# A change to a kernel

A Trainium2 kernel in Tile. Each change is traced through the code before it is run; then its result is given, and at the end why.

## The inputs

From the reference program:

~~~python
D_MODEL = 1024
BATCH = 1
SEQ = 256
DEPTH = 2
D_MIX = D_MODEL
D_LRU = 3 * D_MODEL // 8
D_RET = 3 * D_MODEL // 8
D_SSM = D_MIX - D_LRU - D_RET
LRU_HEADS = 6
LRU_BLOCK = D_LRU // LRU_HEADS
CONV_WIDTH = 4
LRU_C = 8.0
RET_HEADS = 6
RET_HEAD_DIM = D_RET // RET_HEADS
RET_CHUNK = 128
ROPE_BASE = 10000.0
SSM_GROUP = 16
SSM_GROUPS = D_SSM // SSM_GROUP
SSM_STATE = 64
D_FF = ((8 * D_MODEL // 3 + 255) // 256) * 256
N_IN = 2 * D_LRU + 4 * D_RET + D_SSM
SPLITS = (D_LRU, 2 * D_LRU, 2 * D_LRU + D_RET, 2 * D_LRU + 2 * D_RET,
          2 * D_LRU + 3 * D_RET, 2 * D_LRU + 4 * D_RET)
N_MOD = 9
DEEPNORM_ALPHA = (2.0 * DEPTH) ** 0.25
DEEPNORM_BETA = (8.0 * DEPTH) ** -0.25
MACARON_HALF = 0.5
LN_EPS = 1e-5
kernel_name = "hymba_style_lru_retention_s5_macaron_deepnorm"
F32 = jnp.float32
~~~

The reference program's inputs, by name, type and shape:

~~~text
x: float32 [1, 256, 1024]
c: float32 [1, 1024]
positions: int32 [1, 256]
ada_w: float32 [2, 1024, 9216]
ada_b: float32 [2, 9216]
ln_g: float32 [2, 3, 1024]
ln_b: float32 [2, 3, 1024]
ffn1_w1: float32 [2, 1024, 2816]
ffn1_w3: float32 [2, 1024, 2816]
ffn1_w2: float32 [2, 2816, 1024]
mix_w_in: float32 [2, 1024, 2560]
conv_w: float32 [2, 4, 384]
conv_b: float32 [2, 384]
lru_wa: float32 [2, 6, 64, 64]
lru_ba: float32 [2, 384]
lru_wx: float32 [2, 6, 64, 64]
lru_bx: float32 [2, 384]
lru_lam: float32 [2, 384]
ret_gn_g: float32 [2, 384]
ret_gn_b: float32 [2, 384]
ssm_lam_re: float32 [2, 16, 64]
ssm_lam_im: float32 [2, 16, 64]
ssm_log_step: float32 [2, 16]
ssm_b_re: float32 [2, 16, 64, 16]
ssm_b_im: float32 [2, 16, 64, 16]
ssm_c_re: float32 [2, 16, 16, 64]
ssm_c_im: float32 [2, 16, 16, 64]
ssm_d: float32 [2, 256]
ssm_w_glu: float32 [2, 256, 256]
ssm_b_glu: float32 [2, 256]
mix_w_out: float32 [2, 1024, 1024]
ffn2_w1: float32 [2, 1024, 2816]
ffn2_w3: float32 [2, 1024, 2816]
ffn2_w2: float32 [2, 2816, 1024]
~~~

## The kernel

This version passes the check below. Parts that the changes do not touch are left out, as marked.

~~~python
import bisect
import heapq
import math
from contextlib import ExitStack
import concourse.bass as bass
import concourse.tile as tile
from concourse import mybir
from concourse._compat import with_exitstack
F32 = mybir.dt.float32
F32R = mybir.dt.float32r
I32 = mybir.dt.int32
AF = mybir.ActivationFunctionType
ALU = mybir.AluOpType
PSUM = bass.MemoryType.PSUM
L, D, T, FF = 2, 1024, 256, 2816
KD = D // 128
# ... lines 17 to 25 left out
def _cw_parts():
    import numpy as np
    parts, rest = [], TWO_PI
    for _ in range(3):
        m, e = math.frexp(rest)
        p = math.floor(m * 2 ** 11) / 2 ** 11 * 2.0 ** e
        parts.append(p)
        rest -= p
    parts.append(float(np.float32(rest)))
    return parts
CW = _cw_parts()
def _consts():
# ... lines 38 to 44 left out
    c[:, C_MASK:C_QD] = (m[:, [0, 2, 4, 1, 3, 5]] * DH ** -0.5).reshape(128, H * CH)
    qd = np.exp(lg[:, None] * (i + 1.0)[None, :])
    for h in range(H):
        c[(h % 2) * 64:(h % 2) * 64 + 64, C_QD + (h // 2) * 128:C_QD + (h // 2) * 128 + 128] = qd[h]
    c[:, C_KD:C_INV] = (np.exp(lg[None, :] * (CH - 1 - i)[:, None]) * DH ** -0.5)
    half = DH // 2
    c[:, C_INV:C_END] = (10000.0 ** (-(np.arange(half, dtype=np.float32) / np.float32(half)).astype(np.float64)))[None, :]
# ... lines 52 to 57 stand in the diff
            f0 = 512
            if l == 0 and i == 1:
                f0 = 1024
                for n in range(4):
# ... lines 62 to 77 stand in the diff
    for b in _blocks():
        at[tuple(b)] = n
        n += sum((r1 - r0) * (c1 - c0) for _, _, r0, r1, c0, c1 in b)
    return at, n
def _pack(inputs):
    import numpy as np
    at, n = _packed()
    buf = np.empty(n, np.float32)
    for b, o in at.items():
        parts = []
        for nm, l, r0, r1, c0, c1 in b:
            v = np.asarray(inputs[nm])[l, r0:r1, c0:c1]
            parts.append(v.reshape(-1, 128, c1 - c0).transpose(1, 0, 2).reshape(128, -1))
# ... lines 91 to 100 stand in the diff
SMB = 6
LAST_PARTS = [(0, 512), (512, 1024)]
G2 = 6
S2 = 8
SETTINGS = [(7900, 5800)]
E_PE, E_ACT, E_DVE, E_POOL, E_SPQ = range(5)
# ... lines 107 to 112 left out
class Op:
    __slots__ = ("i", "eng", "calls", "dur", "deps", "succ", "tiles", "banks", "func", "prio", "start", "end",
# ... lines 115 to 125 left out
class VT:
# ... lines 127 to 132 left out
    def rearrange(self, *a, **k):
        return self._do("rearrange", *a, **k)
    def bitcast(self, *a):
        return self._do("bitcast", *a)
# ... lines 137 to 139 left out
    def shape(self):
        return self.ap_.shape
# ... lines 142 to 149 left out
class Access:
    __slots__ = ("op", "w", "p0", "p1", "lo", "hi", "iv")
def region(ap):
# ... lines 153 to 155 left out
    for n in list(tile.shape)[1:]:
        row *= n
    p0, f0 = divmod(ap.offset, row)
    p1 = p0 + dims[0][1]
# ... lines 160 to 163 left out
    for s, n in free:
# ... lines 165 to 168 left out
        else:
            rest.append((s, n))
# ... lines 171 to 174 left out
    if tot <= 64:
        for s, n in rest:
            ivs = [b + s * i for b in ivs for i in range(n)]
        ivs = sorted((f0 + b, f0 + b + run) for b in ivs)
    else:
        hi = run + sum(s * (n - 1) for s, n in rest)
        ivs = [(f0, f0 + hi)]
    return p0, p1, ivs
def overlap(x, p0, p1, lo, hi, iv):
# ... lines 184 to 199 left out
class Scheduler:
# ... lines 201 to 207 left out
    def tag(self, pool, name, shape, dt, bufs):
        n = 1
        for x in shape[1:]:
            n *= x
        slots = [pool.tile([128, n], dt, name=f"{name}_slot{i}") for i in range(bufs)]
        g = self.tags[name] = {"bufs": bufs, "n": 0, "used": 0, "slots": slots}
        def tile(shape, nm, d=None):
            key = f"{name}:{g['n']}:{nm}"
            self.tile_info[key] = {"tag": name, "idx": g["n"], "left": 0, "slot": None}
            g["n"] += 1
            v = VT(key, slots[0], ())
            w = 1
            for x in shape[1:]:
                w *= x
            v = v[:shape[0], :w]
            if d is not None and d != dt:
                v = v.bitcast(d)
            if len(shape) > 2:
                names = [f"d{i}" for i in range(len(shape) - 1)]
                v = v.rearrange(f"p ({' '.join(names)}) -> p {' '.join(names)}", **dict(zip(names[1:], shape[2:])))
            return v
        return tile
    def wrap(self, idx, eng):
        sch = self
# ... lines 232 to 236 left out
    def either(self, *engines):
        sch = self
        names = {"copy": {E_ACT: "copy", E_DVE: "tensor_copy"}}
# ... lines 240 to 247 left out
    def fused(self):
        sch = self
# ... lines 250 to 257 left out
    def add(self, eng, m, real, a, k, alts=()):
        if self.fusing and self.cur is not None:
            op, first = self.cur, False
        else:
            op, first = Op(), True
# ... lines 263 to 294 left out
        for x, w in accs:
# ... lines 296 to 305 left out
            p0, p1, iv = region(x)
            lo, hi = iv[0][0], max(b for _, b in iv)
# ... lines 308 to 314 left out
            if bass.MemoryType.PSUM in sp:
                op.banks.add(nm)
                p0, p1, iv = 0, 128, [(0, 512)]
                lo, hi = 0, 512
# ... lines 319 to 353 left out
    def cost(self, eng, m, a, k, out, ins, n, fs, scal, psum, op):
        if eng == E_SPQ:
# ... lines 356 to 360 left out
            src = ins[0].ap_ if isinstance(ins[0], VT) else ins[0]
            return 635 if bass.MemoryType.DRAM not in str(src.space) or len(src.shape) != len(out.shape) else 460
        if eng == E_PE:
# ... lines 364 to 366 left out
            cols = fs
# ... lines 368 to 433 left out
    def run(self, span, slack):
# ... lines 435 to 451 left out
        cols = {}
# ... lines 453 to 480 left out
        def known(x):
            op = ops[x]
            for nm in op.tiles:
                ti = info[nm]
                if ti["tag"]:
                    if ti["slot"] is None:
                        waiting[ti["tag"]].append((x, nm))
# ... lines 488 to 505 left out
        while done < n:
# ... lines 507 to 555 left out
            if e == E_PE:
                tk = int(s / TICK)
                if cols.get(tk - 1, 0) < 3060:
                    d *= 2
                e0 = s
                while True:
                    e1 = min((int(e0 / TICK) + 1) * TICK, s + d)
                    cols[int(e0 / TICK)] = cols.get(int(e0 / TICK), 0) + op.nbytes * (e1 - e0) / d
# ... lines 564 to 578 left out
            order.append(x)
            done += 1
            for y in op.succ:
                lat = LATS[e][ops[y].eng]
# ... lines 583 to 596 left out
    def snapshot(self):
        return ([(o.eng, o.dur, o.start, o.end) for o in self.ops], list(self.order),
                {nm: (ti["slot"], ti.get("prev", -1)) for nm, ti in self.tile_info.items() if ti["tag"]})
    def restore(self, snap):
        per, self.order, slots = snap
        for o, (e, d, s, f) in zip(self.ops, per):
            o.eng, o.dur, o.start, o.end = e, d, s, f
            if o.alts:
                o.calls[0] = (o.alts[e][0],) + o.calls[0][1:]
        for nm, (sl, pv) in slots.items():
# ... lines 607 to 621 left out
    def emit(self):
        for x in sorted(self.order, key=lambda x: self.ops[x].start):
            for real, a, k in self.ops[x].calls:
                real(*[self.place(v) for v in a], **{n: self.place(v) for n, v in k.items()})
# ... lines 626 to 631 left out
def trunk_kernel(ctx: ExitStack, tc: tile.TileContext, a: dict, cst: bass.AP, out: bass.AP):
    nc = tc.nc
    sch = Scheduler()
    V, S, G, PE, SP = [sch.wrap(i, e) for i, e in ((2, nc.vector), (1, nc.scalar), (3, nc.gpsimd), (0, nc.tensor), (4, nc.sync))]
    VG = GV = V
    SV = sch.either((1, nc.scalar), (2, nc.vector))
# ... lines 638 to 644 stand in the diff
    s2_tile = sch.tag(cp, "s2", [128, 512], F32, S2)
    g2_tile = sch.tag(cp, "g2", [128, 512], F32R, G2)
    sm_tile = sch.tag(cp, "sm", [128, 128], F32, SMB)
    ti_tile = sch.tag(cp, "ti", [128, 24], F32, 10)
    r_tile = sch.tag(pp, "r", [128, 512], F32, 8)
    def t4(shape, name, dt=F32):
        return s4_tile(shape, name, dt)
    def t2(shape, name, dt=F32):
        return s2_tile(shape, name, dt)
    def small(shape, name):
        return sm_tile(shape, name)
    def tiny(shape, name):
        return ti_tile(shape, name)
    def bank(name):
        return r_tile([128, 512], name)
    class acc2:
        def __init__(self, name):
            self.h = [bank(f"{name}_{i}") for i in range(2)]
# ... lines 663 to 666 left out
    cs = cp.tile([128, C_END], F32, name="cs")
    ident = cs[:, C_ID:C_ID + 128]
    cond = {n: cp.tile([128, KD * n], F32, name=f"cond{n}") for n in (1, 2, 4)}
    condrep = cp.tile([128, KD, 32], F32, name="condrep")
    hpi = cp.tile([128, 1], F32, name="hpi")
    mhalf = cp.tile([128, 6], F32, name="mhalf")
    PT = cp.tile([128, L, 128], F32, name="PT")
    abT = cp.tile([128, L, 72], F32, name="abT")
    x_res = cp.tile([128, 2, D], F32, name="x_res")
    xTh = cp.tile([128, KD, 2, 128], F32R, name="xTh")
    xTl = cp.tile([128, KD, 2, 128], F32R, name="xTl")
    modFM = cp.tile([128, L, 12, KD], F32, name="modFM")
    SB = cp.tile([128, L, 3, 2, KD], F32, name="SB")
    rc = cp.tile([128, 2, 32], F32, name="rc")
    rs = cp.tile([128, 2, 2, 32], F32, name="rs")
    sp8 = cp.tile([128, 2, L, 3], F32, name="sp8")
    ssmq = cp.tile([128, L, 8, 3], F32, name="ssmq")
    cs8 = cp.tile([128, 2, L, 8, 8], F32, name="cs8")
    gates = cp.tile([128, 2, 3, 128], F32, name="gates")
    glu = cp.tile([128, 2, 256], F32, name="glu")
    gn = cp.tile([128, 2, 384], F32, name="gn")
    B3 = cp.tile([128, 2, 8, 128], F32R, name="B3")
    CT = cp.tile([128, 3, 8, 2, 16], F32, name="CT")
# ... lines 690 to 692 left out
    def reduce_turns(x, k, u):
        V.tensor_scalar(k, x, 1.0 / (TWO_PI * u), MAGIC, op0=ALU.mult, op1=ALU.add)
        V.tensor_scalar(k, k, MAGIC, None, op0=ALU.subtract)
# ... lines 696 to 698 left out
        V.tensor_scalar(x, x, PI_IN, -PI_IN, op0=ALU.min, op1=ALU.max)
    def cosine(dst, tmp, x):
        S.activation(tmp, x, AF.Abs)
        S.activation(dst, tmp, AF.Sin, bias=hpi, scale=-1.0)
    def flat(x):
        return x.rearrange("p a b -> p (a b)")
# ... lines 705 to 716 stand in the diff
            S.copy(hi, raw)
            if low is not None:
                SP.dma_start(flat(lo).bitcast(F32), low)
                self.halves[i] = (hi, lo)
                return
            w = shape[1]
            for j in range(0, shape[1], w):
                VG.tensor_tensor(lo[:, j:j + w], raw[:, j:j + w], hi[:, j:j + w].bitcast(F32), op=ALU.subtract)
            self.halves[i] = (hi, lo)
        def at(self, k, c=slice(None)):
            if self.by_cols:
                i = c.start * 2 // self.nf
                c = slice(c.start - i * self.nf // 2, c.stop - i * self.nf // 2)
            else:
                i, k = divmod(k, self.nk // 2)
            return [x[:, k, c] for x in self.halves[i]]
    where, _ = _packed()
# ... lines 734 to 750 stand in the diff
            SP.dma_start(dr, flat(p.halves[i][1]).bitcast(F32))
            lows[w, r0, c0, i] = dr
    MIX_IN = [(768, 0), (1024, 0), (2304, 1), (1280, 0), (0, 1), (256, 1), (512, 1), (1536, 0), (1792, 0), (2048, 0)]
    def ahead(l, cols, rows):
        out = [lambda c=c, b=b: split_ahead(("mix_w_in", l), 0, D, c, c + 256, b) for c, b in MIX_IN if c in cols]
        return out + [lambda r=r: split_ahead(("mix_w_out", l), r, r + 256, 0, D, False) for r in rows]
    class Background:
        def __init__(self, items=(), slots=1):
            self.items, self.rate, self.due = list(items), len(items) / slots, 0.0
        def step(self):
            self.due += self.rate
            while self.items and self.due >= 1.0 - 1e-9:
                self.items.pop(0)()
                self.due -= 1.0
        def flush(self):
            while self.items:
                self.items.pop(0)()
    def mm3(o, lh, ll, rh, rl, start, stop):
        PE.matmul(o, lh, rh, start=start, stop=False)
        PE.matmul(o, lh, rl, start=False, stop=False)
        PE.matmul(o, ll, rh, start=False, stop=stop)
    def cond_columns(n):
        rows, w = KD * n, 128 // n
        cr = small([rows, w], f"cr{n}")
        SP.dma_start(cr, a["c"].rearrange("b (k p) -> (b k) p", p=w))
        th = small([rows, w], f"ct{n}")
        S.activation(th, cr, AF.Tanh, scale=0.5)
        V.scalar_tensor_tensor(out=th, in0=th, scalar=1.0, in1=cr, op0=ALU.add, op1=ALU.mult)
        rp = small([rows, w, n], f"cv{n}")
        V.tensor_scalar(rp, th.rearrange("r (w o) -> r w o", o=1).to_broadcast([rows, w, n]), 0.5, None, op0=ALU.mult)
        pt = bank(f"ptc{n}")
        PE.transpose(pt[:, 0:rows], rp.rearrange("r w n -> r (w n)"), ident[0:rows, 0:rows])
        S.copy(cond[n], pt[:, 0:rows])
    def add_cond(acc, raw, ck, first, on_v):
        if first:
            S.activation(acc, raw, AF.Identity, scale=ck)
        elif on_v:
            V.scalar_tensor_tensor(out=acc, in0=raw, scalar=ck, in1=acc, op0=ALU.mult, op1=ALU.add)
        else:
            S.activation(raw, raw, AF.Identity, scale=ck)
            GV.tensor_tensor(acc, acc, raw, op=ALU.add)
# ... lines 792 to 798 stand in the diff
        def chunk(c):
            return bass.AP(tensor=a["ada_w"].tensor, offset=a["ada_w"][l0, c * w, j0 * D].offset,
# ... lines 801 to 808 stand in the diff
                SP.dma_start(raws[k], chunk(2 * q + k))
            if q == 0:
                box["a"], box["g"] = t4([128, D], f"ada{nm}"), t4([128, D], f"adg{nm}")
            acc, acg = box["a"], box["g"]
            c0, c1 = [cond[n][:, 2 * q + k:2 * q + k + 1] for k in range(2)]
            if q == 0:
                V.tensor_scalar(acc, raws[0], c0, None, op0=ALU.mult)
            else:
                add_cond(acc, raws[0], c0, False, True)
            add_cond(acg, raws[1], c1, q == 0, False)
# ... lines 819 to 821 left out
        def fin():
            aa = box["a"]
            sums = small([128, n, KD], f"adm{nm}")
            for h in range(2):
                ps = bank(f"adas{nm}{h}")
                for k in range(4):
                    kk = 4 * h + k
                    PE.transpose(ps[:, k * 128:(k + 1) * 128], aa[:, kk * 128:(kk + 1) * 128], ident)
                V.tensor_reduce(sums[:, :, 4 * h:4 * h + 4], ps.rearrange("p (k w v) -> p v k w", k=4, v=n),
                                axis=mybir.AxisListType.X, op=ALU.add)
            for v, (l, j) in enumerate(vecs):
                V.tensor_tensor(modFM[:, l, j, :], sums[:, v, :], abT[:, l, 8 * j:8 * j + 8], op=ALU.add)
            for l, j in vecs:
# ... lines 835 to 837 left out
    def ada_matmul(l, j):
        nm = f"{l}_{j}"
        raws = []
        box = {}
        def item(q):
            for k in range(2):
                raws.append(t4([128, D], f"adaw{nm}_{2 * q + k}"))
                SP.dma_start(raws[-1], a["ada_w"][l, (2 * q + k) * 128:(2 * q + k) * 128 + 128, j * D:j * D + D])
            if q == 0:
                box["ps"] = bank(f"adv{nm}")
            if q % 2:
                with sch.fused():
                    for kk in range(2 * q - 2, 2 * q + 2):
                        for b in range(4):
                            PE.matmul(box["ps"][32 * b:32 * b + 32, 0:256], condrep[:, kk, :],
                                      raws[kk][:, 256 * b:256 * b + 256], start=(kk == 0), stop=(kk == 7))
            if q == 3:
                fin()
        def fin():
            ev = t2([128, 256], f"adev{nm}")
            S.copy(ev, box["ps"][:, 0:256])
            pt = bank(f"adas{nm}")
            for h in range(2):
                PE.transpose(pt[:, h * 128:h * 128 + 128], ev[:, h * 128:h * 128 + 128], ident)
# ... lines 862 to 867 left out
    def gate_row(l, j):
        pt = bank(f"gtt{l}_{j}")
        PE.transpose(pt[0:32, 0:128], modFM[:, l, j:j + 4, :].rearrange("p j k -> p (j k)"), ident)
        row = small([32, 128], f"gtr{l}_{j}")
        S.mul(row, pt[0:32, 0:128], 1.0 if j == 5 else 0.5)
        gtd[l, j // 3] = dp.tile([D], F32, name=f"gtd{l}_{j}")
        SP.dma_start(gtd[l, j // 3].rearrange("(k p) -> k p", p=128), row[0:8, :])
    def ln_of(l, s):
        return (l, s - 1) if s else ((l - 1, 2) if l else None)
    def make_SB(l, s):
# ... lines 878 to 883 left out
        else:
            pl, ps = prev
            V.tensor_tensor(Bo, So, fm(pl, R_LNB + 8 * ps, 8), op=ALU.mult)
            V.tensor_tensor(Bo, Bo, sh, op=ALU.add)
            V.tensor_tensor(So, So, fm(pl, R_LNG + 8 * ps, 8), op=ALU.mult)
    def scale_half(l, s, t, h, src, eng):
        m = t2([128, 4, 128], f"m{l}{s}{t}{h}")
# ... lines 891 to 898 left out
        hi = xTh[:, 4 * h:4 * h + 4, t, :]
# ... lines 900 to 906 left out
    def to_features(l, s, t):
        pss = []
        for h in range(2):
            ps = bank(f"xt{l}{s}{t}{h}")
# ... lines 911 to 921 left out
    class End:
# ... lines 923 to 941 left out
        def norm(self, t):
# ... lines 943 to 949 left out
            if self.nxt is None:
                for c0, c1 in LAST_PARTS:
                    hs = slice(c0, c1)
# ... lines 953 to 971 left out
    def ffn(l, s, nxt, last_features, bg, todo, start=None, late=None):
        w1, w3, w2 = [(f"ffn{1 if s == 0 else 2}_{n}", l) for n in ("w1", "w3", "w2")]
# ... lines 974 to 989 left out
        def token_gate(c, t, h1, h3):
            g = gate(h1, h3, f"{l}{s}{c}{t}")
            ps = bank(f"gp{l}{s}{c}{t}")
# ... lines 993 to 997 left out
        def down(t, p, b0, parts=((0, 512), (512, 1024))):
            for k in range(2):
                gh, gl = blocks[b0 + k, t]
                for c0, c1 in parts:
                    hs = slice(c0, c1)
# ... lines 1003 to 1009 left out
        def half_pieces(w, c, nm, eng=None):
# ... lines 1011 to 1025 left out
        else:
            p1 = half_pieces(w1, 0, "w1")
# ... lines 1028 to 1042 left out
        for u in range(n_units):
            f0 = n0 + 256 * u
            nm = f"{l}{s}u{u}"
            hs = []
# ... lines 1047 to 1084 left out
        S.activation(e, e, AF.Exp, scale=-1.0)
# ... lines 1086 to 1157 left out
    def mix_params(l, P):
        box = {}
        def load():
# ... lines 1161 to 1170 left out
            for i, nm in enumerate(("ssm_b_re", "ssm_b_im")):
                SP.dma_start(box["b"][:, i], a[nm][l].rearrange("(j g) s h -> (g s) j h", g=2))
            box["c"] = []
            for i, nm in enumerate(("ssm_c_re", "ssm_c_im")):
                cn = ld[:, 1 + i, :].rearrange("p (u d s) -> p u d s", u=2, d=2)
                src = a[nm][l].rearrange("(u g) h s -> (g h) u s", u=2)
                for d in range(2):
                    SP.dma_start(cn[:, :, d, :], src)
                box["c"].append(cn)
# ... lines 1180 to 1183 left out
        def b_coef():
# ... lines 1185 to 1191 left out
            for par in range(2):
                ph = slice(par * 64, par * 64 + 64)
                V.tensor_tensor(box["E"][0][ph, :, par, :], pre[ph, 0], pim[ph, 1], op=ALU.subtract)
                V.tensor_tensor(box["E"][1][ph, :, par, :], pre[ph, 1], pim[ph, 0], op=ALU.add)
            bc_trans()
        def bc_trans():
            for i in range(2):
                E = box["E"][i].rearrange("p j g h -> p j (g h)")
                e3 = t4([128, 8, 3, 32], f"e3{l}{i}", F32R)
                for n in range(2):
                    S.copy(e3[:, :, n, :], E)
                V.tensor_tensor(e3[:, :, 2, :], E, e3[:, :, 0, :].bitcast(F32), op=ALU.subtract)
                for u in range(2):
                    ps = bank(f"btp{l}{i}{u}")
                    for j in range(4):
                        PE.transpose(ps[0:96, j * 128:(j + 1) * 128],
                                     e3[:, 4 * u + j].rearrange("p n c -> p (n c)").bitcast(F32), ident)
                    S.copy(B3[0:96, i, 4 * u:4 * u + 4, :].rearrange("p j s -> p (j s)"), ps[0:96, :])
            for i in range(2):
                ps = bank(f"ctp{l}{i}")
                for u in range(2):
                    PE.transpose(ps[:, u * 128:(u + 1) * 128], box["c"][i][:, u].rearrange("p d s -> p (d s)"), ident)
                pv = ps[:, 0:256].rearrange("p (j g h) -> p j g h", g=2, h=16)
                for par in range(2):
                    ph = slice(par * 64, par * 64 + 64)
                    if i == 0:
                        S.copy(CT[ph, 0, :, par, :], pv[ph, :, par, :])
# ... lines 1219 to 1221 left out
        def table_start():
            P.tcs = [t4([128, 8, 128], f"tc{l}"), t4([128, 8, 128], f"ts{l}")]
            G.memset(P.tcs[0][:, :, 0:1], 1.0)
            G.memset(P.tcs[1][:, :, 0:1], 0.0)
        def table_step(n):
# ... lines 1227 to 1230 left out
            c0, s0 = tcs[0][:, :, 0:m], tcs[1][:, :, 0:m]
            w = t2([128, 8, 64], f"tw{l}{n}")[:, :, 0:m]
            c1, s1 = tcs[0][:, :, m:2 * m], tcs[1][:, :, m:2 * m]
            GV.tensor_tensor(c1, c0, cb, op=ALU.mult)
            GV.tensor_tensor(w, s0, sb, op=ALU.mult)
            GV.tensor_tensor(c1, c1, w, op=ALU.subtract)
            GV.tensor_tensor(s1, s0, cb, op=ALU.mult)
            GV.tensor_tensor(w, c0, sb, op=ALU.mult)
# ... lines 1239 to 1245 left out
            P.e128 = (cs8[:, 0, l, :, 7:8], cs8[:, 1, l, :, 7:8])
        def t_a():
            table_start()
            for n in range(5):
                table_step(n)
        return [load, b_coef, t_a, lambda: table_step(5), lambda: table_step(6), table_decay]
# ... lines 1252 to 1257 stand in the diff
        zq = {}
        def zqs(t, i):
            b, c = (2, t) if i == 2 else (t, i)
            if b not in zq:
                zq[b] = bank(f"zq{l}{b}")
            return zq[b][:, c * 256:c * 256 + 256]
        def mm_t(o, t, p):
            for k in range(KD):
                mm3(o, xTh[:, k, t, :], xTl[:, k, t, :], *p.at(k), k == 0, k == KD - 1)
        def mm_f(o, p, cc):
            w = slice(cc * 128, (cc + 1) * 128)
            for k in range(KD):
                mm3(o, *p.at(k, w), xTh[:, k], xTl[:, k], k == 0, k == KD - 1)
        def rot(t, c):
            zc = zqs(t, c).rearrange("p (h r i) -> p h r i", r=2, i=32)
            cb = rc[:, t, :].rearrange("p (a b i) -> p a b i", a=1, b=1).to_broadcast([128, 4, 2, 32])
            A = t2([128, 4, 2, 32], f"ra{l}{t}{c}")
            B = t2([128, 4, 2, 32], f"rb{l}{t}{c}")
# ... lines 1276 to 1280 left out
        def wq(i):
            return cols(768 + 256 * i, f"wq{i}", G if i == 2 else None)
# ... lines 1283 to 1288 left out
        us = t2([128, 2, 256], f"uss{l}")
        bu = bank(f"us{l}")
        pu = cols(2304, "wus", by_cols=True)
        for cc in range(2):
            mm_f(bu[:, cc * 256:(cc + 1) * 256], pu, cc)
        S.copy(us.rearrange("p u t -> p (u t)"), bu)
        uh, ul = [g2_tile([128, 512], f"us{x}{l}") for x in "hl"]
        S.copy(uh, bu)
        V.tensor_tensor(ul, bu, uh.bitcast(F32), op=ALU.subtract)
        u3 = [g2_tile([128, 512], f"us3{l}{q}") for q in range(4)]
        for q in range(4):
            for n, src in enumerate((uh, ul, uh)):
                SP.dma_start(u3[q][32 * n:32 * n + 32, :].bitcast(F32), src[32 * q:32 * q + 32, :].bitcast(F32))
        for c in range(2):
            rot(0, c)
        bg.step()
# ... lines 1305 to 1311 left out
        def lru_in(i):
            bl[i] = bank(f"bl{l}{i}")
            p = cols(256 * i, f"wl{i}", by_cols=True)
# ... lines 1315 to 1322 left out
        def bu_mm(*js):
            for j in js:
                bb[j] = bank(f"bu{l}{j}")
                for i in range(2):
                    PE.matmul(bb[j][:, i * 256:i * 256 + 256], B3[0:96, i, j, :],
                              u3[j % 4][0:96, j // 4 * 256:j // 4 * 256 + 256])
        def bu_rot(*js):
            for j in js:
# ... lines 1331 to 1334 left out
                src = bb[j].rearrange("p (c t) -> p c t", c=4)
                p1 = t2([128, 4, 128], f"p1{l}{j}")
                p2 = t2([128, 4, 128], f"p2{l}{j}")
                for p, tab in ((p1, tcv), (p2, tsv)):
                    V.tensor_tensor(p, src, tab[:, j:j + 1, :].to_broadcast([128, 4, 128]), op=ALU.mult)
                GV.tensor_tensor(v[u][0][:, :, j % 4, :], p1[:, 0:2, :], p2[:, 2:4, :], op=ALU.add)
# ... lines 1341 to 1409 left out
        qTd = t2([128, 384], f"qTd{l}")
        def ret_T(t):
            for w_, dst, nm in ((0, qT, "qT"), (1, kT, "kT")):
                tp = bank(f"qkt{l}{t}{w_}")
                for i in range(3):
                    PE.transpose(tp[:, i * 128:(i + 1) * 128],
                                 qk[t][:, 6 * w_ + 2 * i:6 * w_ + 2 * i + 2, :].rearrange("p h d -> p (h d)"), ident)
                dst[t] = t2([128, 384], f"{nm}{l}{t}")
                S.copy(dst[t], tp[:, 0:384])
                if t == 1 and w_ == 0:
                    V.tensor_tensor(qTd, tp[:, 0:384], cs[:, C_QD:C_KD], op=ALU.mult)
        def ret_scores(t):
            sc = acc2(f"sc{l}{t}")
            for h in range(H):
                ph = slice((h % 2) * 64, (h % 2) * 64 + 64)
                hc = slice((h // 2) * 128, (h // 2) * 128 + 128)
                sc0 = (h % 2) * 512 + (h // 2) * 128
                PE.matmul(sc[:, sc0:sc0 + 128], kT[t][ph, hc], qT[t][ph, hc])
            pm[t] = t4([128, 2, 384], f"pm{l}{t}")
            for rr in range(2):
                V.tensor_tensor(pm[t][:, rr, :], sc[:, rr * 512:rr * 512 + 384],
                                cs[:, C_MASK + rr * 384:C_MASK + rr * 384 + 384], op=ALU.mult)
# ... lines 1432 to 1434 left out
        for j in range(3):
            rg[j] = bank(f"rg{l}{j}")
            for w_ in range(2):
                PE.matmul(rg[j][:, w_ * 256:w_ * 256 + 256], gates[:, w_, j, :], uc[:, j, :])
# ... lines 1439 to 1443 left out
        bg.step()
        kd0 = t2([128, 6, 64], f"kd0{l}")
        VG.tensor_tensor(kd0, qk[0][:, 6:12, :], cs[:, C_KD:C_INV].rearrange("p (h o) -> p h o", o=1)
                        .to_broadcast([128, 6, 64]), op=ALU.mult)
        za = [bank(f"za{l}{t}") for t in range(2)]
        p = cols(1536, "wv0", G)
# ... lines 1450 to 1455 left out
        VG.tensor_tensor(iu, iu, uc, op=ALU.mult)
# ... lines 1457 to 1463 left out
        bg.step()
        p = cols(1792, "wv1", G)
        for t in range(2):
            mm_t(za[t][:, 256:512], t, p)
        for t in range(2):
            vv[t] = t2([128, 384], f"vv{l}{t}")
            gs[t] = t2([128, 384], f"gs{l}{t}")
            S.copy(vv[t], za[t][:, 0:384])
# ... lines 1472 to 1474 left out
        VG.tensor_tensor(iu, iu, r, op=ALU.mult)
        hs = r
        V.tensor_tensor_scan(hs.rearrange("p j t -> p (j t)"), av.rearrange("p j t -> p (j t)"),
                             iu.rearrange("p j t -> p (j t)"), 0.0, op0=ALU.mult, op1=ALU.add)
        VG.tensor_tensor(hs, hs, gl, op=ALU.mult)
        def put(k0, nk, src, ts=range(2)):
            for t in ts:
                hi = xTh[:, k0:k0 + nk, t, :]
                sv = src[:, :, t * 128:(t + 1) * 128]
                S.copy(hi, sv)
                VG.tensor_tensor(xTl[:, k0:k0 + nk, t, :], sv, hi.bitcast(F32), op=ALU.subtract)
        kv = t2([128, 3, 2, 64], f"kv{l}")
        G.memset(kv, 0.0)
        kvp = bank(f"kvp{l}")
        for i in range(3):
            PE.matmul(kvp[:, i * 128:(i + 1) * 128], kd0[:, 2 * i:2 * i + 2, :].rearrange("p h d -> p (h d)"),
                      vv[0][:, i * 128:(i + 1) * 128])
# ... lines 1492 to 1498 stand in the diff
                for i in range(3):
                    PE.matmul(o[:, i * 128:(i + 1) * 128], qTd[:, i * 128:(i + 1) * 128],
                              kv[:, i].rearrange("p r e -> p (r e)"), start=(i == 0), stop=False)
            for h in range(H):
                hd = slice(h * 64, (h + 1) * 64)
                PE.matmul(o[:, hd], pm[t][:, h % 2, (h // 2) * 128:(h // 2) * 128 + 128], vv[t][:, hd],
                          start=(t == 0), stop=(t == 0 or h == H - 1))
            ov[t] = o[:, 0:384].rearrange("p (h d) -> p h d", d=64)
        def gn_a(t):
            mu = tiny([128, 6, 1], f"mu{l}{t}")
            V.tensor_reduce(mu, ov[t], axis=mybir.AxisListType.X, op=ALU.add)
            V.tensor_scalar(mu, mu, 1.0 / 64.0, None, op0=ALU.mult)
            dv = dvs[t] = t2([128, 6, 64], f"dv{l}{t}")
            V.tensor_tensor(dv, ov[t], mu.to_broadcast([128, 6, 64]), op=ALU.subtract)
            sq = t2([128, 6, 64], f"sq{l}{t}")
            S.activation(sq, dv, AF.Square)
            var = vars_[t] = tiny([128, 6, 1], f"var{l}{t}")
# ... lines 1516 to 1519 left out
        def gn_b(t):
            dv, var = dvs[t], vars_[t]
            VG.tensor_tensor(dv, dv, var.to_broadcast([128, 6, 64]), op=ALU.mult)
            dvf = dv.rearrange("p h d -> p (h d)")
            GV.tensor_tensor(dvf, dvf, gn[:, 0, :], op=ALU.mult)
            GV.tensor_tensor(dvf, dvf, gn[:, 1, :], op=ALU.add)
        def ret_put(t):
            dvf = dvs[t].rearrange("p h d -> p (h d)")
            tp = bank(f"yrt{l}{t}")
            for i in range(3):
# ... lines 1530 to 1535 stand in the diff
        y_part(1, 1)
        gn_a(0)
        ys = t2([128, 2, 256], f"ys{l}")
        for u in range(2):
            V.scalar_tensor_tensor(out=ys[:, u, :], in0=us[:, u, :], scalar=fm(l, R_SD + u, 1),
                                   in1=ybox["y"][:, u * 256:(u + 1) * 256], op0=ALU.mult, op1=ALU.add)
        S.activation(ys, ys, AF.Gelu_apprx_tanh)
        ret_out(1)
        gn_b(0)
        bg.step()
        gn_a(1)
        gn_b(1)
        zb = [bank(f"zb{l}{t}") for t in range(2)]
# ... lines 1549 to 1555 stand in the diff
                PE.matmul(gps[:, o * 256:(o + 1) * 256], glu[:, k, o * 128:(o + 1) * 128], ys[:, k, :],
                          start=(k == 0), stop=(k == 1))
        sg = t2([128, 2, 256], f"sg{l}")
        for o in range(2):
            S.activation(sg[:, o, :], gps[:, o * 256:(o + 1) * 256], AF.Sigmoid, bias=fm(l, R_BG + o, 1))
        VG.tensor_tensor(sg, sg, ys, op=ALU.mult)
        for t in range(2):
            S.activation(gs[t][:, 128:384], zb[t][:, 0:256], AF.Silu)
# ... lines 1564 to 1579 stand in the diff
            ret_put(t)
        bg.flush()
        make_SB(l, 2)
        for h in range(2):
            for i in range(3):
                outp(0, q[i], i + 1, False, i == 2, [h])
            end.half(0, y[0], h)
# ... lines 1587 to 1594 left out
    def param_loads():
        r = row_tiles["r"] = t4([128, L, 128], "rows")
# ... lines 1597 to 1599 left out
        for row, nm, n in ((R_LNG, "ln_g", 24), (R_LNB, "ln_b", 24), (R_CW, "conv_w", 12)):
            todo.append((r[row:row + n, :, :], a[nm].rearrange("l s (k p) -> (s k) l p", p=128)))
        for row, nm, n in ((R_CB, "conv_b", 3), (R_BA, "lru_ba", 3), (R_BX, "lru_bx", 3), (R_LAM, "lru_lam", 3),
                           (R_SD, "ssm_d", 2), (R_BG, "ssm_b_glu", 2)):
            todo.append((r[row:row + n, :, :], a[nm].rearrange("l (k p) -> k l p", p=128)))
        for row, nm in ((R_LR, "ssm_lam_re"), (R_LI, "ssm_lam_im")):
            todo.append((r[row:row + 8, :, :], a[nm].rearrange("l (j g) s -> j l (g s)", g=2)))
        pb["posi"] = cp.tile([128, 2, 1], I32, name="posi")
        todo.append((pb["posi"], a["positions"].rearrange("b (t p o) -> p (b t) o", p=128, o=1)))
        todo.append((ls[R_LS:R_LS + 8], a["ssm_log_step"].rearrange("l (j g o) -> j l g o", g=2, o=1)))
        return [lambda o=o, i=i: SP.dma_start(o, i) for o, i in todo]
    def param_transposes(pt):
# ... lines 1612 to 1614 left out
        for l in range(L):
            PE.transpose(pt[:, l * 128:(l + 1) * 128], r[:, l, :], ident)
        S.copy(PT.rearrange("p l r -> p (l r)"), pt[:, 0:L * 128])
    def ada_bias_load():
        r = row_tiles["a"] = t4([128, L, 128], "arows")
        G.memset(r, 0.0)
        SP.dma_start(r[0:72, :, :], a["ada_b"].rearrange("l (k p) -> k l p", p=128))
    def ada_bias_transpose():
        pt = bank("pta")
        for l in range(L):
            PE.transpose(pt[:, l * 128:(l + 1) * 128], row_tiles["a"][:, l, :], ident)
        S.copy(abT, pt[:, 0:L * 128].rearrange("p (l r) -> p l r", l=L)[:, :, 0:72])
    SECTIONS = [(0, 2), (2, 2), (4, 2), (6, 2)]
    def begin(hs):
        w1, w3 = ("ffn1_w1", 0), ("ffn1_w3", 0)
        SP.dma_start(ident, cst[:, C_ID:C_ID + 128])
# ... lines 1631 to 1636 left out
        for i in range(3):
            hs[i].update({t: bank(f"hs{i}{t}") for t in range(2)})
        later = lambda which: None
        for n, (k0, nk) in enumerate(SECTIONS):
            f0, f1 = k0 * 128, (k0 + nk) * 128
            raws = []
            for q in range(4):
                raw = t4([128, 2, 2 * (f1 - f0)], f"adaf{n}{q}")
                SP.dma_start(raw.rearrange("p k f -> p (k f)"),
                             block(*[("ada_w", 0, q * 256 + k * 128, q * 256 + k * 128 + 128, j * D + f0, j * D + f1)
                                     for k in range(2) for j in range(2)]))
# ... lines 1648 to 1657 stand in the diff
                    for b in range(4):
                        PE.matmul(pv[32 * b:32 * b + 32, :], condrep[:, 2 * b + h, :], raws[2 * b + h],
                                  start=(h == 0), stop=(h == 1))
            ev = t2([128, 512], f"adev{n}")
            S.copy(ev, pv)
            xt = bank(f"xt{n}")
            for t in range(2):
                for k in range(nk):
                    kk = k0 + k
                    PE.transpose(xt[:, (t * nk + k) * 128:(t * nk + k + 1) * 128],
                                 x_res[:, t, kk * 128:(kk + 1) * 128], ident)
            xs = t2([128, 2, nk, 128], f"xs{n}")
            S.copy(xs.rearrange("p t k c -> p (t k c)"), xt[:, 0:2 * nk * 128])
            ps = bank(f"adas{n}")
            for k in range(2 * nk):
                PE.transpose(ps[:, k * 128:k * 128 + 128], ev[:, k * 128:k * 128 + 128], ident)
            mo = modFM[:, 0, 0:2, k0:k0 + nk]
            V.tensor_reduce(mo, ps.rearrange("p (j k b r) -> p j k b r", j=2, k=nk, b=4)[:, :, :, :, 0],
                            axis=mybir.AxisListType.X, op=ALU.add)
            V.tensor_tensor(mo, mo, abT[:, 0, 0:16].rearrange("p (j k) -> p j k", j=2)[:, :, k0:k0 + nk], op=ALU.add)
            V.tensor_scalar(SB[:, 0, 0, 0, k0:k0 + nk], modFM[:, 0, 1, k0:k0 + nk], 1.0, None, op0=ALU.add)
            for t in range(2):
                m = t2([128, nk, 128], f"m{n}{t}")
                for k in range(nk):
                    kk = k0 + k
# ... lines 1683 to 1687 left out
                sec = (slice(None), slice(k0, k0 + nk), t)
                (S.copy if t else V.tensor_copy)(xTh[sec], m)
                V.tensor_tensor(xTl[sec], m, xTh[sec].bitcast(F32), op=ALU.subtract)
            p0.convert(0, G)
            p0.convert(1, V)
            p1.convert(0, G)
            def products(which, k0=k0, nk=nk, pieces=((p0, 0), (p0, 1), (p1, 0))):
                for i in which:
                    p, pi = pieces[i]
                    hi, lo = p.halves[pi]
                    for t in range(2):
                        for k in range(nk):
                            kk = k0 + k
                            mm3(hs[i][t], xTh[:, kk, t, :], xTl[:, kk, t, :], hi[:, k, :], lo[:, k, :],
# ... lines 1702 to 1711 left out
        SP.dma_start(cs[:, C_MASK:C_END], cst[:, C_MASK:C_END])
    ADA_N = (2, 4)
    with tc.manual_schedule():
        Ps = [MixParams() for _ in range(L)]
        def ada(*groups, ring=False):
            return [f for g in groups for f in ada_group(g, ring)]
        def adam(*vecs):
            return [f for v in vecs for f in ada_matmul(*v)]
        def attach(items, extra):
            return [(lambda f=f, g=extra.get(i): (f(), g and g())) for i, f in enumerate(items)]
        def merge(a_, b_):
            n = [((i + 0.5) / len(x), x[i]) for x in (a_, b_) for i in range(len(x))]
            return [f for _, f in sorted(n, key=lambda v: v[0])]
        all_in = [c for c, _ in MIX_IN]
        feat = None
        for l in range(L):
            mp = mix_params(l, Ps[l])
            if l == 0:
                def param_start():
                    for f in param_loads():
                        f()
                    param_transposes(bank("ptp"))
                    param_exps()
                items = ada([(0, 2), (0, 3), (0, 4), (0, 5)])
                extra = dict(enumerate([param_start] + param_steps()))
                extra.update({7: mp[0], 9: mp[1], 10: mp[2], 11: mp[3], 13: mp[4], 14: mp[5]})
                bg = Background(merge(attach(items, extra), ahead(0, [], ())), 5)
# ... lines 1739 to 1745 stand in the diff
            feat = mixer(l, Ps[l], (l, 2), feat, late)
            bg = Background(ada([(0, 8), (1, 0)], [(1, 1), (1, 2), (1, 3), (1, 4)]) if l == 0 else [], 7)
            feat = ffn(l, 2, (l + 1, 0) if l + 1 < L else None, feat, bg, [] if l else [(1, 0)])
        sch.solve(SETTINGS, 8)
        sch.emit()
_INS = ['x', 'c', 'positions', 'ada_w', 'ada_b', 'ln_g', 'ln_b', 'conv_w', 'conv_b', 'lru_wa', 'lru_ba', 'lru_wx', 'lru_bx', 'lru_lam',
        'ret_gn_g', 'ret_gn_b', 'ssm_lam_re', 'ssm_lam_im', 'ssm_log_step', 'ssm_b_re', 'ssm_b_im',
        'ssm_c_re', 'ssm_c_im', 'ssm_d', 'ssm_w_glu', 'ssm_b_glu']
def kernel(**inputs):
# ... lines 1755 to 1759 left out
    for name in _INS:
        v = np.ascontiguousarray(inputs[name])
        arrays[f"in_{name}_dram"] = v
        aps[name] = nc.dram_tensor(f"in_{name}_dram", v.shape, mybir.dt.from_np(v.dtype), kind="ExternalInput").ap()
    arrays["in_pack_dram"] = _pack(inputs)
    aps["pack"] = nc.dram_tensor("in_pack_dram", arrays["in_pack_dram"].shape, F32, kind="ExternalInput").ap()
    c = _consts()
    arrays["in_cst_dram"] = c
    cst = nc.dram_tensor("in_cst_dram", c.shape, F32, kind="ExternalInput").ap()
    out = nc.dram_tensor("out_0_dram", (1, T, D), F32, kind="ExternalOutput").ap()
# ... lines 1770 to 1773 left out
~~~

## The check

Each version is built for the chip and then run in the instruction-level simulator with its race detector on. The run must end, and the outputs must be finite and agree with the reference within bounds. A version can fail by a data race, a semaphore race, a deadlock, NaN or inf, wrong values, a read of memory that it has not written, or a refusal by the build. The simulator fills memory that was never written with NaN and refuses most reads of bytes that still belong to an earlier tile. Tile gives a tile its slot at its first write; tiles of one tag take their slots in the order in which the code first writes them, while other ready work may be reordered; a deadlock over slots is found when the kernel is built.

## Change 1, to the kernel above

~~~diff
--- before.py
+++ after.py
@@ -52,6 +52,12 @@
     return c
 def _blocks():
     out = []
+    def rows(w, l, r0, r1, c0, c1):
+        m = (r0 + r1) // 2
+        return [[(w, l, r0, m, c0, c1)], [(w, l, m, r1, c0, c1)]]
+    def cols(w, l, r0, r1, c0, c1):
+        m = (c0 + c1) // 2
+        return [[(w, l, r0, r1, c0, m)], [(w, l, r0, r1, m, c1)]]
     for l in range(L):
         for i in (1, 2):
             w1, w3, w2 = [f"ffn{i}_w{n}" for n in (1, 3, 2)]
@@ -62,16 +68,23 @@
                     for q in range(4):
                         out.append([("ada_w", 0, q * 256 + k * 128, q * 256 + k * 128 + 128, j * D + n * 256, j * D + n * 256 + 256)
                                     for k in range(2) for j in range(2)])
-                    out.append([(w, 0, n * 256, n * 256 + 256, 0, 512) for w in (w1, w3)])
+                    out += [[(w, 0, n * 256, n * 256 + 256, 0, 512)] for w in (w1, w3)]
                     out.append([(w1, 0, n * 256, n * 256 + 256, 512, 1024)])
-                out += [[(w3, 0, h * 512, h * 512 + 512, 512, 1024)] for h in range(2)]
+                for h in range(2):
+                    out += rows(w3, 0, h * 512, h * 512 + 512, 512, 1024)
             else:
-                out += [[(w, l, h * 512, h * 512 + 512, 0, 512)] for w in (w1, w3) for h in range(2)]
+                for w in (w1, w3):
+                    for h in range(2):
+                        out += rows(w, l, h * 512, h * 512 + 512, 0, 512)
             for f in range(f0, FF, 256):
-                out += [[(w, l, 0, D, f, f + 256)] for w in (w1, w3)]
-            out += [[(w2, l, f, f + 256, 0, D)] for f in range(0, FF, 256)]
-        out += [[("mix_w_in", l, 0, D, c, c + 256)] for c in range(0, 2560, 256)]
-        out += [[("mix_w_out", l, c, c + 256, 0, D)] for c in range(0, D, 256)]
+                for w in (w1, w3):
+                    out += cols(w, l, 0, D, f, f + 256)
+            for f in range(0, FF, 256):
+                out += rows(w2, l, f, f + 256, 0, D)
+        for c in range(0, 2560, 256):
+            out += (cols if c < 768 or c == 2304 else rows)("mix_w_in", l, 0, D, c, c + 256)
+        for c in range(0, D, 256):
+            out += rows("mix_w_out", l, c, c + 256, 0, D)
     return out
 def _packed():
     at, n = {}, 0
@@ -91,10 +104,9 @@
         v = np.concatenate(parts, axis=1)
         buf[o:o + v.size] = v.reshape(-1)
     return buf
-FFN_SLOTS = 21
 HI_W, LO_W, LO_G, AF_W = 1024, 1024, 512, 512
 HB = 8
-RB = 3
+RB = 6
 S4 = 12
 TAIL = 3
 LATE = 2
@@ -638,7 +650,7 @@
     cp = ctx.enter_context(tc.tile_pool(name="cp", bufs=1))
     pp = ctx.enter_context(tc.tile_pool(name="pp", bufs=1, space=PSUM))
     dp = ctx.enter_context(tc.tile_pool(name="dp", bufs=1, space=bass.MemoryType.DRAM))
-    raw_tile = sch.tag(cp, "raw", [128, 2048], F32, RB)
+    raw_tile = sch.tag(cp, "raw", [128, 1024], F32, RB)
     hi_tile = sch.tag(cp, "wh", [128, 1024], F32R, HB)
     lo_tile = sch.tag(cp, "wl", [128, 1024], F32R, HB)
     s4_tile = sch.tag(cp, "s4", [128, D], F32, S4)
@@ -705,12 +717,12 @@
     class Piece:
         def __init__(self, nk, nf, srcs, nm, by_cols=False):
             self.nk, self.nf, self.nm, self.by_cols = nk, nf, nm, by_cols
-            self.raw = raw_tile([128, 2, nk // 2, nf] if not by_cols else [128, nk, 2, nf // 2], nm)
+            self.raws = [raw_tile([128, nk // 2, nf] if not by_cols else [128, nk, nf // 2], f"{nm}r{i}") for i in range(len(srcs))]
             self.halves = [None, None]
-            for dst, src in srcs(self.raw):
-                SP.dma_start(dst, src)
+            for raw, src in zip(self.raws, srcs):
+                SP.dma_start(flat(raw), src)
         def convert(self, i, eng, low=None):
-            raw = self.raw[:, :, i, :] if self.by_cols else self.raw[:, i]
+            raw = self.raws[i]
             shape = list(raw.shape)
             hi = hi_tile(shape, f"{self.nm}h{i}")
             lo = lo_tile(shape, f"{self.nm}l{i}")
@@ -734,17 +746,22 @@
     def block(*parts):
         n = sum((r1 - r0) * (c1 - c0) for _, _, r0, r1, c0, c1 in parts) // 128
         return a["pack"][where[parts]:where[parts] + 128 * n].rearrange("(p f) -> p f", p=128)
-    def piece(w, r0, r1, c0, c1, nm, eng=None, by_cols=False):
-        p = Piece((r1 - r0) // 128, c1 - c0,
-                  lambda raw: [(raw.rearrange("p a b c -> p (a b c)"), block((*w, r0, r1, c0, c1)))], nm, by_cols)
+    def half_blocks(w, r0, r1, c0, c1, by_cols):
+        r, c = (r0 + r1) // 2, (c0 + c1) // 2
+        if by_cols:
+            return [block((*w, r0, r1, c0, c)), block((*w, r0, r1, c, c1))]
+        return [block((*w, r0, r, c0, c1)), block((*w, r, r1, c0, c1))]
+    def piece(w, r0, r1, c0, c1, nm, eng=None, by_cols=False, native=False):
+        p = Piece((r1 - r0) // 128, c1 - c0, half_blocks(w, r0, r1, c0, c1, by_cols), nm, by_cols)
+        if native:
+            return p
         for i in range(2):
             p.convert(i, eng or V, lows.get((w, r0, c0, i)))
         return p
     lows = {}
     def split_ahead(w, r0, r1, c0, c1, by_cols):
         nm = f"{w[0]}{w[1]}_{r0}_{c0}"
-        p = Piece((r1 - r0) // 128, c1 - c0,
-                  lambda raw: [(raw.rearrange("p a b c -> p (a b c)"), block((*w, r0, r1, c0, c1)))], f"sa{nm}", by_cols)
+        p = Piece((r1 - r0) // 128, c1 - c0, half_blocks(w, r0, r1, c0, c1, by_cols), f"sa{nm}", by_cols)
         for i in range(2):
             p.convert(i, V)
             dr = dp.tile([128, 1024], F32, name=f"gtdl{nm}_{i}")
@@ -792,7 +809,7 @@
     def ada_group(vecs, ring=False):
         n = len(vecs)
         w = 128 // n
-        (l0, j0), (l1, j1) = vecs[:2]
+        (l0, j0), (l1, j1) = vecs[0], vecs[min(1, n - 1)]
         nm = f"{l0}_{j0}"
         step = (l1 - l0) * D * 9 * D + (j1 - j0) * D
         box = {}
@@ -801,8 +818,7 @@
                            ap=[[9 * D, w], [step, n], [1, D]])
         def item(q):
             if ring:
-                rr = raw_tile([128, 2, D], f"adar{nm}_{q}")
-                raws = [rr[:, k, :] for k in range(2)]
+                raws = [raw_tile([128, D], f"adar{nm}_{2 * q + k}") for k in range(2)]
             else:
                 raws = [t4([128, D], f"adaw{nm}_{2 * q + k}") for k in range(2)]
             for k in range(2):
@@ -1252,6 +1268,7 @@
     OUT_ORDER = [(0, 1), (6, 7), (2, 3), (4, 5)]
     def mixer(l, P, nxt, last_features, bg):
         win, wout = ("mix_w_in", l), ("mix_w_out", l)
+        native = l in (0,)
         def cols(c0, nm, eng=None, by_cols=False):
             return piece(win, 0, D, c0, c0 + 256, f"{nm}{l}", eng, by_cols)
         qk = [t4([128, 12, 64], f"qk{l}{t}") for t in range(2)]
@@ -1492,7 +1509,7 @@
         kvv = kvp[:, 0:384].rearrange("p (i r e) -> p i r e", r=2, e=64)
         for rr in range(2):
             S.copy(kv[rr * 64:rr * 64 + 64, :, rr, :], kvv[rr * 64:rr * 64 + 64, :, rr, :])
-        ov, dvs, vars_ = {}, {}, {}
+        ov, dvs, vars_, yT = {}, {}, {}, {}
         def ret_out(t):
             o = bank(f"o{l}{t}")
             if t == 1:
@@ -1530,6 +1547,10 @@
                 PE.transpose(tp[:, i * 128:(i + 1) * 128], dvf[:, i * 128:(i + 1) * 128], ident)
             hi = xTh[:, 3:6, t, :]
             tv = tp[:, 0:384].rearrange("p (k t) -> p k t", k=3)
+            if native:
+                yT[t] = t2([128, 3, 128], f"yT{l}{t}")
+                S.copy(yT[t], tv)
+                return
             S.copy(hi, tv)
             V.tensor_tensor(xTl[:, 3:6, t, :], tv, hi.bitcast(F32), op=ALU.subtract)
         ret_out(0)
@@ -1549,7 +1570,8 @@
         p = cols(2048, "wv2", G)
         for t in range(2):
             mm_t(zb[t][:, 0:256], t, p)
-        put(0, 3, hs)
+        if not native:
+            put(0, 3, hs)
         gps = bank(f"glups{l}")
         for o in range(2):
             for k in range(2):
@@ -1564,16 +1586,26 @@
             dvf = dvs[t].rearrange("p h d -> p (h d)")
             VG.tensor_tensor(dvf, dvf, gs[t], op=ALU.mult)
         bg.step()
-        put(6, 2, sg)
+        if not native:
+            put(6, 2, sg)
+        def features_of(k, t):
+            ts = slice(t * 128, t * 128 + 128)
+            if k < 3:
+                return hs[:, k, ts]
+            return sg[:, k - 6, ts] if k >= 6 else yT[t][:, k - 3, :]
         end = End(l, 1, nxt)
         y = [acc2(f"ym{l}{t}") for t in range(2)]
         def outp(t, p, n, first, last, halves=range(2)):
             for i, k in enumerate(OUT_ORDER[n]):
                 for h in halves:
                     hs_ = slice(h * 512, (h + 1) * 512)
+                    if native:
+                        PE.matmul(y[t][:, hs_], features_of(k, t), p.raws[i][:, 0, hs_],
+                                  start=first and i == 0, stop=last and i == 1)
+                        continue
                     mm3(y[t][:, hs_], xTh[:, k, t, :], xTl[:, k, t, :], *p.at(i, hs_),
                         first and i == 0, last and i == 1)
-        ps = [piece(wout, k0 * 128, k1 * 128 + 128, 0, D, f"wo{l}{k0}") for k0, k1 in OUT_ORDER]
+        ps = [piece(wout, k0 * 128, k1 * 128 + 128, 0, D, f"wo{l}{k0}", native=native) for k0, k1 in OUT_ORDER]
         p, q = ps[0], ps[1:]
         for t in range(2):
             outp(t, p, 0, True, False)
@@ -1648,10 +1680,8 @@
                 raws += [raw[:, k, :] for k in range(2)]
             for t in range(2):
                 SP.dma_start(x_res[:, t, f0:f1], a["x"][0, t * 128:(t + 1) * 128, f0:f1])
-            p0 = Piece(2 * nk, 512, lambda raw: [(raw.rearrange("p i k f -> p (i k f)"), block(*[(*w, f0, f1, 0, 512) for w in (w1, w3)]))],
-                       f"ws{n}0")
-            p1 = Piece(2 * nk, 512, lambda raw: [(raw[:, 0].rearrange("p k f -> p (k f)"), block((*w1, f0, f1, 512, 1024)))],
-                       f"ws{n}1")
+            p0 = Piece(2 * nk, 512, [block((*w, f0, f1, 0, 512)) for w in (w1, w3)], f"ws{n}0")
+            p1 = Piece(2 * nk, 512, [block((*w1, f0, f1, 512, 1024))], f"ws{n}1")
             pv = bank(f"adv{n}")
             for h in range(2):
                 with sch.fused():
@@ -1739,7 +1769,8 @@
                 late = Background(adam((0, 6), (0, 7)), 3)
             else:
                 items = ada([(1, 5), (1, 6), (1, 7), (1, 8)])
-                bg = Background(merge(attach(items, {2: mp[0], 4: mp[1], 6: mp[2], 8: mp[3], 10: mp[4], 12: mp[5]}),
+                g = max(1, min(2, len(items) // 7))
+                bg = Background(merge(attach(items, {g * (i + 1): f for i, f in enumerate(mp[:6])}),
                                       ahead(1, all_in[7:], (0, 256, 512, 768))), 7)
                 late = Background([], 3)
             feat = ffn(l, 0, (l, 1), feat, bg, [(l, 1)], None if l else begin, late)
~~~

### Trace

1. The hunks in order.
 - `_blocks`: packed weight blocks are cut into halves by `rows` or `cols`, which changes the keys of `where`.
 - Constants: `FFN_SLOTS` goes; `RB` goes from 3 to 6.
 - Tag `raw`: six slots of [128,1024] replace three of [128,2048].
 - `Piece`: one raw tile and one DMA per half, in `self.raws`.
 - `piece`, `split_ahead`: sources come from `half_blocks`; `native=True` skips conversion.
 - `ada_group`: guarded `vecs` index; ring raws become two tiles.
 - `mixer`: layer 0 is `native`; `put(0,3,hs)`, `put(6,2,sg)` and the split in `ret_put` are skipped; tag `s2` gains `yT`; `outp` multiplies F32 features by raw F32 weights.
 - `begin`: `p0`, `p1` get source lists.
 - Layer-1 background: hook keys become `g * (i + 1)`.

2. Space: 3 × 2048 × 4 = 24576 bytes per partition before, 6 × 1024 × 4 = 24576 after. No new pool or tag appears, so the SBUF total does not move.

3. Do the `where` keys match what is asked for? `at[tuple(b)] = n` keys on a tuple of parts, and `block` looks up `where[parts]`, also a tuple of parts. For mix_w_in, `_blocks` uses `cols` for c = 0, 256, 512 and 2304. The printed readers of those are `cols(2304, "wus", by_cols=True)` and `cols(256 * i, f"wl{i}", by_cols=True)`; `MIX_IN` flags the same four with 1. The readers `wq`, `wv0`, `wv1`, `wv2` use rows, as packed. For mix_w_out, `k0*128` to `k1*128+128` with pairs (0,1), (6,7), (2,3), (4,5) gives 256-row blocks on multiples of 256, halved at 128 rows. These agree. The FFN callers are left out, so their `by_cols` choices cannot be checked here.

4. Layout inside a half. `_pack` writes `(k 128) c` as partition-major with k outside c. A row half of mix_w_out is [128,1,1024]; a row half of mix_w_in is [128,4,256]; a column half is [128,8,128]. Each is 1024 words per partition, and `flat(raw)` is "p a b -> p (a b)" over exactly that order. `convert` takes `self.raws[i]`, still three-dimensional, and `flat(lo)` remains valid. `at` indexes `halves` with the same halving: by columns c.start*2//nf, by rows k//(nk//2). It agrees with the new order.

5. `begin`: `p0` is `Piece(4, 512, two sources)`, so each raw is [128,2,512] = 1024 words. Its blocks are 256 rows × 512 columns, 2*512 words per partition, and `_blocks` now emits each as a one-part list. `p1` has one source, one raw, and only `p1.convert(0, G)` is called. `raws[1]` never exists and the printed code never asks for it.

6. Ring raws in `ada_group`: [128, D] is 1024 words, one whole slot. The DMA fills it from `chunk(2*q+k)`, then the adds read it. With two or four vecs, `vecs[min(1, n - 1)]` is still `vecs[1]`, so `step` keeps its value.

7. Native raws: `ps` creates eight raw tiles while `RB` is 6. Does this wedge? Tiles 0..5 (pieces 0, 1, 2) take all six slots. Tiles 6 and 7 (rows 4 and 5) need those of tiles 0 and 1. The only readers of 0 and 1 are `outp(t, p, 0, True, False)` for t = 0 and 1, which touch `ps[0]` and `hs`, never tiles 6 or 7. So 0 and 1 free first, 6 and 7 load, and then `outp(0, q[i], i + 1, ...)` at i = 2 reads them. Nothing in the printed code between needs another raw slot: layer 0's `late` is `adam((0, 6), (0, 7))`, which uses `t4`. FFN pieces come later in tag order. No cycle forms.

8. `yT` in tag `s2`, eight slots. Near the end the live tiles are `dvs[0]`, `dvs[1]`, `gs[0]`, `gs[1]`, `sg`, and then `yT[0]`, `yT[1]`: seven. `ys` has its last read at `VG.tensor_tensor(sg, sg, ys)`; `qTd`, `kv` and `vv` end with `ret_out(1)`. After the transposes of `dvs`, only `sg` and two `yT` stay held. The background's `adev` tiles have slots left.

9. `hs` is now kept until the last k = 2 matmul. It is [128,3,256], 768 words, wider than an `s2` slot. The line that allocates its tile `r` is left out; `adam` needs four `t4` tiles at once per fused group of matmuls out of twelve, which leaves room if `hs` holds one of them.

10. Is every feature written before it is read? OUT_ORDER's trips: n = 0 reads hs rows 0 and 1; n = 1 reads `sg` 0 and 1; n = 2 reads `hs[:, 2]` and `yT[t][:, 0]`; n = 3 reads `yT[t][:, 1]` and `[:, 2]`. `ret_put(t)` runs after the n = 0 products and before the printed n ≥ 1 products, so the dictionary entry exists. `S.copy(yT[t], tv)` fills all 3 × 128 columns. `hs` is final after the multiply by `gl`; `sg` after its multiply by `ys`.

11. Operands: lhsT is [128,128] F32 in SBUF, rhs `p.raws[i][:, 0, hs_]` is [128,512] F32, and the output is one 512-word PSUM bank. The Trainium skill's PSUM page limits a matmul to one bank of 512 fp32 and wants the first of a group to clear the written bits. For t = 0, `start` is true only for n = 0, i = 0, per half, and `stop` only for i = 1 of the last pair: eight contributions, k = 0..7 once each. The raw halves are indexed by i, matching row k0 + i.

12. Does anything still read the skipped `xTh`/`xTl` writes in layer 0? The native branch `continue`s before `mm3`, and `piece` returns before `convert`. `features_of` replaces all eight rows. Unsplit F32 products are no less exact than the three-term split, so the bounds are not strained. In layer 1 `native` is false and the old path stands, with `lows` keyed unchanged by `(w, r0, c0, i)`.

13. Hooks: with four vecs w = 32, so 1024/32 = 32 chunks, two per item, 16 items. 16 // 7 = 2 gives g = 2 and keys 2, 4, ..., 12, the old ones.

14. Weighing: no fault follows from the printed lines. The riskiest access is the reuse of raw slots 0 and 1 by tiles 6 and 7. It is closed by `outp(t, p, 0, True, False)` being the only reader of the first pair, ahead of every q product. What remains open are the left-out FFN callers, any left-out use of `.raw` or `FFN_SLOTS`, and slot pressure in `t4`. The version is expected to pass.

Verdict before the run: it passes the check (chance of passing: 86 in 100).

### Result

The version passed the check. It also gave the right result on a Trainium2 chip.

## Why change 1 passed

A near version was refused by the build:

~~~text
ValueError: only gpsimd can initiate dmas that cast (dtypes that differ, or float32r to float32r), but attempted to cast in_=AP(tensor=DRamTensorHandle(name='in_pack_dram', shape=VecI64([44040192]), dtype=dt.float32r, base_partition=0, manual_sbuf_range=None, manual_base_name=None, donated_from=None), offset=524288, ap=[[1024, 128], [1, 1024]], const_val=None, runtime_checks=(), dep_tracking_offset=None) to out=AP(tensor=Tile(name='raw_slot0_63', shape=VecI64([128, 1024]), dtype=dt.float32r, base_partition=0, manual_sbuf_range=None, manual_base_name=None, donated_from=None), offset=0, ap=[[1024, 128], [1, 1024]], const_val=None, runtime_checks=(), dep_tracking_offset=None)
[cut]
~~~

From that version to this one (the hunks that bear on the fault; 7 others are left out):

~~~diff
--- before.py
+++ after.py
@@ -651,6 +651,7 @@
     pp = ctx.enter_context(tc.tile_pool(name="pp", bufs=1, space=PSUM))
     dp = ctx.enter_context(tc.tile_pool(name="dp", bufs=1, space=bass.MemoryType.DRAM))
-    raw_tile = sch.tag(cp, "raw", [128, 1024], F32R, RB)
+    raw_tile = sch.tag(cp, "raw", [128, 1024], F32, RB)
     hi_tile = sch.tag(cp, "wh", [128, 1024], F32R, HB)
+    lo_tile = sch.tag(cp, "wl", [128, 1024], F32R, HB)
     s4_tile = sch.tag(cp, "s4", [128, D], F32, S4)
     s2_tile = sch.tag(cp, "s2", [128, 512], F32, S2)
@@ -720,17 +721,19 @@
             self.halves = [None, None]
             for raw, src in zip(self.raws, srcs):
-                SP.dma_start(flat(raw), src.bitcast(F32R))
+                SP.dma_start(flat(raw), src)
         def convert(self, i, eng, low=None):
             raw = self.raws[i]
             shape = list(raw.shape)
             hi = hi_tile(shape, f"{self.nm}h{i}")
-            S.copy(hi, raw.bitcast(F32))
+            lo = lo_tile(shape, f"{self.nm}l{i}")
+            S.copy(hi, raw)
             if low is not None:
-                lo = raw_tile(shape, f"{self.nm}l{i}")
                 SP.dma_start(flat(lo).bitcast(F32), low)
                 self.halves[i] = (hi, lo)
                 return
-            VG.tensor_tensor(raw, raw.bitcast(F32), hi.bitcast(F32), op=ALU.subtract)
-            self.halves[i] = (hi, raw)
+            w = shape[1]
+            for j in range(0, shape[1], w):
+                VG.tensor_tensor(lo[:, j:j + w], raw[:, j:j + w], hi[:, j:j + w].bitcast(F32), op=ALU.subtract)
+            self.halves[i] = (hi, lo)
         def at(self, k, c=slice(None)):
             if self.by_cols:
~~~

The easiest break is the dtype of the new half loads. `SP.dma_start(flat(raw), src)` runs on the sync queue and fills a slot that native matmuls later read directly. `raw_tile = sch.tag(cp, "raw", [128, 1024], F32, RB)` keeps the destination F32, and `pack` is declared F32, so nothing casts. `lo`, which is F32R, is filled from `low` through `flat(lo).bitcast(F32)`.

The near version allocated `raw` as F32R and issued `src.bitcast(F32R)`. The message refuses exactly that pair, `in_pack_dram` as float32r into `raw_slot0_63` as float32r, because only gpsimd may cast. Its offset 524288 is four ada_w blocks of 4 × 128 × 256 = 131072 words, so it names the first w1 block, loaded by `p0`. The rule stands in the message, and the Trainium skill's DMA page agrees: a float32r destination always casts, and casting is SWDGE only. The build stopped there, so the near version's other differing lines did not reach the simulator.

The block keys hold as well: `_blocks` packs mix_w_in columns 0, 256, 512 and 2304 with `cols`, the four that the mixer reads with `by_cols=True`.

The trace in hindsight. Steps 3, 4 and 7 carry the forecast: keys, half layouts and raw slot reuse. No step tested whether the new sync-queue loads cast, the point on which the near version fell.

Step 8 is false: "seven" live tiles. In code order both `gs` are last read before any `yT` write, and each `dvs[t]` is transposed before `yT[t]` is written. Of the seven it lists, at most five are needed together: both `dvs`, both `gs` and `sg`, before the first `yT` write. In code order, from that write on it is at most three: `dvs[1]`, `sg` and `yT[0]`, or `sg` and both `yT`.

Step 9 guesses the tile that holds `hs`. Step 12 asserts its accuracy claim. Step 10 covers only the printed products; the n ≥ 1 products for t = 1 stand in left-out lines.

The pass settles the left-out FFN keys, any stale `.raw` or `FFN_SLOTS` use, and `t4` pressure.

To carry over. When a change retypes or re-cuts a staging tile loaded from the sync queue, check the dtype of both DMA ends: a float32r destination counts as a cast even from float32r and is refused outside gpsimd, while an F32 view of both ends is a plain copy.
